# HGRN2 mixer: direct lower-bound gate formula, reordered projections and activation-table phases, batched output norm

A Trainium2 kernel in Tile, reviewed for correctness before it was run.

## The reference

~~~python
import functools
import jax, jax.numpy as jnp
from jax import lax
import numpy as np
D_MODEL = 1024
BATCH = 1
SEQ = 256
DEPTH = 2
N_MIXERS = 2
N_SUB = 3
EPS = 1e-6
HG_KDIM = 128
HG_HEADS = D_MODEL // HG_KDIM
HG_VDIM = D_MODEL // HG_HEADS
HG_F = HG_HEADS * HG_KDIM
HG_CHUNK = 64
GM_FFN = 6 * D_MODEL
GM_HALF = GM_FFN // 2
GM_GROUPS = 8
GM_GDIM = GM_HALF // GM_GROUPS
GM_CHUNK = 128
D_FF = ((8 * D_MODEL // 3 + 127) // 128) * 128
N_HGRN = (DEPTH + 1) // 2
N_GMLP = DEPTH // 2
kernel_name = "hybrid_hgrn2_gmlp_macaron_adaln"
def rms_norm(h, g):
    hf = h.astype(jnp.float32)
    y = hf * lax.rsqrt(jnp.mean(hf * hf, axis=-1, keepdims=True) + EPS)
    return (y * g.astype(jnp.float32)).astype(h.dtype)
def layer_norm(h, g, b):
    hf = h.astype(jnp.float32)
    mu = jnp.mean(hf, axis=-1, keepdims=True)
    d = hf - mu
    y = d * lax.rsqrt(jnp.mean(d * d, axis=-1, keepdims=True) + EPS)
    return (y * g.astype(jnp.float32) + b.astype(jnp.float32)).astype(h.dtype)
def swiglu(h, w_in, w_out):
    a, b = jnp.split(h @ w_in, 2, axis=-1)
    return (jax.nn.silu(a) * b) @ w_out
def hgrn2_mix(h, w_in, w_out, out_norm, lb):
    B, S, _ = h.shape
    f32 = jnp.float32
    proj = h @ w_in
    q, f, i, g = jnp.split(proj, [HG_F, 2 * HG_F, 2 * HG_F + D_MODEL], axis=-1)
    q = jax.nn.silu(q.astype(f32))
    fx = f.astype(f32)
    log_f = jnp.logaddexp(jnp.log(lb), jnp.log1p(-lb) + jax.nn.log_sigmoid(fx))
    k = (1.0 - lb) * jax.nn.sigmoid(-fx)
    nc = S // HG_CHUNK
    def to_chunks(t, d):
        return t.reshape(B, nc, HG_CHUNK, HG_HEADS, d).transpose(1, 0, 3, 2, 4)
    qc = to_chunks(q, HG_KDIM)
    kc = to_chunks(k, HG_KDIM)
    vc = to_chunks(i.astype(f32), HG_VDIM)
    bc = jnp.cumsum(to_chunks(log_f, HG_KDIM), axis=3)
    causal = jnp.tril(jnp.ones((HG_CHUNK, HG_CHUNK), bool))[:, :, None]
    def step(state, inp):
        qb, kb, vb, bb = inp
        o_inter = jnp.einsum('bhtk,bhkv->bhtv', qb * jnp.exp(bb), state)
        diff = bb[:, :, :, None, :] - bb[:, :, None, :, :]
        decay = jnp.exp(jnp.where(causal, diff, -jnp.inf))
        scores = jnp.einsum('bhtk,bhtsk,bhsk->bhts', qb, decay, kb)
        o_intra = jnp.einsum('bhts,bhsv->bhtv', scores, vb)
        b_last = bb[:, :, -1:, :]
        k_dec = kb * jnp.exp(b_last - bb)
        new_state = state * jnp.exp(b_last[:, :, 0, :, None]) + jnp.einsum('bhsk,bhsv->bhkv', k_dec, vb)
        return new_state, o_inter + o_intra
    state0 = jnp.zeros((B, HG_HEADS, HG_KDIM, HG_VDIM), f32)
    _, o = lax.scan(step, state0, (qc, kc, vc, bc))
    o = o.transpose(1, 0, 3, 2, 4).reshape(B, S, HG_HEADS, HG_VDIM)
    gate = jax.nn.silu(g.astype(f32)).reshape(B, S, HG_HEADS, HG_VDIM)
    o = rms_norm(o, out_norm) * gate
    return o.reshape(B, S, D_MODEL).astype(h.dtype) @ w_out
def gmlp_mix(h, w_in, b_in, ln_g, ln_b, w_s, b_s, w_out):
    B, S, _ = h.shape
    z = jax.nn.gelu(h @ w_in + b_in)
    u, v = jnp.split(z, 2, axis=-1)
    v = layer_norm(v, ln_g, ln_b)
    nc = S // GM_CHUNK
    vc = v.reshape(B, nc, GM_CHUNK, GM_GROUPS, GM_GDIM)
    ws = w_s * jnp.tril(jnp.ones((GM_CHUNK, GM_CHUNK), w_s.dtype))[None]
    vm = jnp.einsum('gts,bnsgc->bntgc', ws, vc) + b_s.T[None, None, :, :, None]
    return (u * vm.reshape(B, S, GM_HALF)) @ w_out
def sublayer(x, fn, pre_g, post_g, shift, scale, gate, res_w):
    h = rms_norm(x, pre_g) * (1.0 + scale) + shift
    return x + res_w * gate * rms_norm(fn(h), post_g)
def setup_inputs(seed: int = 0) -> dict:
    key = jax.random.key(seed)
    ks = jax.random.split(key, 24)
    f32 = jnp.float32
    def nrm(k, shape, s):
        return s * jax.random.normal(k, shape, f32)
    return {
        "x": nrm(ks[0], (BATCH, SEQ, D_MODEL), 1.0),
        "c": nrm(ks[1], (BATCH, D_MODEL), 1.0),
        "ada_w": nrm(ks[2], (DEPTH, D_MODEL, 3 * N_SUB * D_MODEL), 0.5 * D_MODEL ** -0.5),
        "ada_b": nrm(ks[3], (DEPTH, 3 * N_SUB * D_MODEL), 0.02),
        "norm_pre": 1.0 + nrm(ks[4], (DEPTH, N_SUB, D_MODEL), 0.02),
        "norm_post": 1.0 + nrm(ks[5], (DEPTH, N_SUB, D_MODEL), 0.02),
        "ffn_w_in": nrm(ks[6], (DEPTH, 2, D_MODEL, 2 * D_FF), D_MODEL ** -0.5),
        "ffn_w_out": nrm(ks[7], (DEPTH, 2, D_FF, D_MODEL), D_FF ** -0.5),
        "hg_w_in": nrm(ks[8], (N_HGRN, D_MODEL, 2 * HG_F + 2 * D_MODEL), D_MODEL ** -0.5),
        "hg_w_out": nrm(ks[9], (N_HGRN, D_MODEL, D_MODEL), D_MODEL ** -0.5),
        "hg_out_norm": 1.0 + nrm(ks[10], (N_HGRN, HG_VDIM), 0.02),
        "hg_lb": nrm(ks[11], (DEPTH + 1, HG_F), 0.1),
        "gm_w_in": nrm(ks[12], (N_GMLP, D_MODEL, GM_FFN), D_MODEL ** -0.5),
        "gm_b_in": nrm(ks[13], (N_GMLP, GM_FFN), 0.02),
        "gm_ln_g": 1.0 + nrm(ks[14], (N_GMLP, GM_HALF), 0.02),
        "gm_ln_b": nrm(ks[15], (N_GMLP, GM_HALF), 0.02),
        "gm_w_s": nrm(ks[16], (N_GMLP, GM_GROUPS, GM_CHUNK, GM_CHUNK), GM_CHUNK ** -0.5),
        "gm_b_s": 1.0 + nrm(ks[17], (N_GMLP, GM_GROUPS, GM_CHUNK), 0.02),
        "gm_w_out": nrm(ks[18], (N_GMLP, GM_HALF, D_MODEL), GM_HALF ** -0.5),
    }
def reference(x, c, ada_w, ada_b, norm_pre, norm_post, ffn_w_in, ffn_w_out,
              hg_w_in, hg_w_out, hg_out_norm, hg_lb,
              gm_w_in, gm_b_in, gm_ln_g, gm_ln_b, gm_w_s, gm_b_s, gm_w_out):
    B = x.shape[0]
    lb_all = jnp.cumsum(jax.nn.softmax(hg_lb.astype(jnp.float32), axis=0), axis=0)
    cond = jax.nn.silu(c)
    for i in range(DEPTH):
        mod = (cond @ ada_w[i] + ada_b[i]).reshape(B, 3 * N_SUB, D_MODEL)[:, :, None, :]
        j = i // N_MIXERS
        if i % N_MIXERS == 0:
            mixer = functools.partial(hgrn2_mix, w_in=hg_w_in[j], w_out=hg_w_out[j],
                                      out_norm=hg_out_norm[j], lb=lb_all[i])
        else:
            mixer = functools.partial(gmlp_mix, w_in=gm_w_in[j], b_in=gm_b_in[j], ln_g=gm_ln_g[j],
                                      ln_b=gm_ln_b[j], w_s=gm_w_s[j], b_s=gm_b_s[j], w_out=gm_w_out[j])
        fns = (functools.partial(swiglu, w_in=ffn_w_in[i, 0], w_out=ffn_w_out[i, 0]),
               mixer,
               functools.partial(swiglu, w_in=ffn_w_in[i, 1], w_out=ffn_w_out[i, 1]))
        res_ws = (0.5, 1.0, 0.5)
        for s in range(N_SUB):
            x = sublayer(x, fns[s], norm_pre[i, s], norm_post[i, s],
                         mod[:, 3 * s], mod[:, 3 * s + 1], mod[:, 3 * s + 2], res_ws[s])
    return x
_drawn_inputs = setup_inputs
def setup_inputs(seed=0):
    import zlib
    import numpy as np
    out = dict(_drawn_inputs(seed))
    spreads = {}
    factors = {'norm_pre': 4.254,
     'norm_post': 5.616,
     'hg_out_norm': 7.929,
     'hg_lb': 8.0,
     'gm_b_in': 8.0,
     'gm_ln_g': 8.0,
     'gm_ln_b': 8.0,
     'gm_b_s': 8.0}
    for name, (base, spread) in spreads.items():
        noise = np.random.default_rng([zlib.crc32(name.encode()), seed]).standard_normal(out[name].shape)
        drawn = base * np.exp(spread * noise) if base else spread * noise
        out[name] = __import__('jax').numpy.asarray(drawn.astype(out[name].dtype))
    for name, factor in factors.items():
        out[name] = (out[name] * factor).astype(out[name].dtype)
    return out
~~~

## The kernel before

This version passed the check below.

Parts that the change does not touch are left out, as marked.

~~~python
from contextlib import ExitStack
import numpy as np
import concourse.bacc as bacc
import concourse.bass as bass
import concourse.tile as tile
from concourse import mybir
from concourse.bass_utils import run_bass_kernel_spmd
F32 = mybir.dt.float32
F32R = mybir.dt.float32r
BF16 = mybir.dt.bfloat16
I32 = mybir.dt.int32
AF = mybir.ActivationFunctionType
ALU = mybir.AluOpType
PSUM = bass.MemoryType.PSUM
P = 128
D = 1024
S = 256
KC = D // P
NT = S // P
DFF = 2816
GH = 3072
EPS = 1e-6
LEVELS = (64, 32, 16, 8, 4, 2, 1)
_INS = ["x", "c", "ada", "adab", "npre", "npost", "wffn", "whg", "onorm", "lb",
        "wgmv", "wgmu", "gbin", "gbinu", "glng", "glnb", "gws", "gbs",
        "ident", "lmask", "rmask", "tmask"]
class Body:
    def __init__(self, ctx, tc, ins, out):
        self.ctx, self.tc, self.nc, self.out = ctx, tc, tc.nc, out
        self.d = dict(zip(_INS, ins))
        pool = lambda name, bufs, **k: ctx.enter_context(tc.tile_pool(name=name, bufs=bufs, **k))
# ... lines 32 to 47 left out
    def after(self, ins, prev):
        if prev is not None:
            self.tc.add_manual_dep(
# ... lines 51 to 54 left out
    def paced(self, ins):
        self.after(ins, self.gate)
        self.gate = None
    def table(self, name):
        t = self.tc.keep_in_program_order(self.nc.scalar.preload_act_table_set(name))
        for u in self.users:
            self.after(t, u)
        self.tbl, self.users = t, []
    def tact(self, out, src, fn, **k):
        ins = self.after(self.nc.scalar.activation(out, src, fn, **k), self.tbl)
        self.users.append(ins)
        return ins
    def rsqrt(self, out, v):
        nc, n = self.nc, v.shape[-1]
        t = lambda tag, dt=F32: self.tiny.tile([P, n], dt, tag=f"{tag}{n}", name=tag)
# ... lines 70 to 85 left out
    def t4(self, n=1024, dt=F32):
        return self.p4.tile([P, 1024], dt, tag="t4", name="t4")[:, 0:n]
    def t2(self, n=512, dt=F32):
        return self.p2.tile([P, 512], dt, tag="t2", name="t2")[:, 0:n]
    def wtile(self, dt=F32R):
        return self.whl.tile([P, 2048], dt, tag="w", name="w")
    def wblock(self, ap, n=2048):
        nc = self.nc
        hi, lo = self.wtile(), self.wtile()
        for h in range(2):
            sl = slice(h * n // 2, (h + 1) * n // 2)
            raw = self.raw.tile([P, 1024], F32, tag="raw", name="raw")[:, 0:n // 2]
# ... lines 98 to 122 left out
    def ada_setup(self):
# ... lines 124 to 126 left out
        self.mod = [self.const.tile([P, 24], F32, name=f"mod{i}") for i in range(6)]
        self.cond = self.const.tile([P, D], F32, name="cond")
        self.ring = 0
    def ada(self, upto):
        nc = self.nc
        while self.ada_next < min(upto, 144):
            i = self.ada_next
            if self.ring and i % 3:
                t = self.p4.tile([P, D], F32, tag="t4", name="ada")
            else:
                t = self.adap.tile([P, D], F32, tag="ada", name="ada")
            self.load(t, self.d["ada"][i])
            junk = self.scr.tile([P, D], BF16, tag="junkv", name="junkv")
# ... lines 140 to 142 left out
    def pre_cols(self, s, k0=0, k1=KC, cols=None):
        nc = self.nc
        self.ada(24 * s + 2 * k1)
        if cols is None:
            cols = (self.cols.tile([P, KC], F32, tag="A", name="A"),
                    self.cols.tile([P, KC], F32, tag="shift", name="shift"))
# ... lines 149 to 156 left out
    def gate_tile(self, s, res_w):
        nc = self.nc
        self.ada(24 * s + 24)
        g = self.cols.tile([P, KC], F32, tag="gate", name="gate")
        nc.vector.tensor_add(g, self.mod[s][:, 16:24], self.adab[:, 24 * s + 16:24 * s + 24])
        nc.vector.scalar_tensor_tensor(g, g, res_w, self.npost[:, s, :], op0=ALU.mult, op1=ALU.mult)
        ps = self.acc.tile([P, 512], F32, tag="acc", name="gps")
        nc.tensor.transpose(ps[0:KC, 0:P], g, self.ident)
        row = self.cols.tile([KC, P], F32, tag="grow", name="grow")
        nc.scalar.copy(row, ps[0:KC, 0:P])
        flat = self.dram.tile([KC, P], F32, tag="gflat", name="gflat")
        nc.gpsimd.dma_start(flat, row)
        G = self.act.tile([P, D], F32, tag="G", name="G")
        nc.gpsimd.dma_start(G, flat.rearrange("k p -> (k p)").unsqueeze(0).to_broadcast([P, D]))
        return G
    def alloc_h(self):
        return (self.act.tile([P, NT, KC, P], F32R, tag="hhi", name="hhi"),
                self.act.tile([P, NT, KC, P], F32R, tag="hlo", name="hlo"))
    def rstd(self, src, second):
        nc = self.nc
        s2 = self.tiny.tile([P, 2], F32, tag="s2", name="s2")
        be = self.tiny.tile([P, 1], F32, tag="be", name="be")
        for h in range(2):
            junk = self.scr.tile([P, 512], BF16, tag="junka", name="junka")
# ... lines 181 to 185 left out
        r = self.tiny.tile([P, 1], F32, tag="r", name="r")
        sq = self.tiny.tile([P, 1], F32, tag="sq", name="sq")
# ... lines 188 to 190 left out
    def prenorm(self, t, hT, A, sh, r):
        nc = self.nc
        xn = self.scr.tile([P, D], F32, tag="xn", name="xn")
        for h in range(2):
# ... lines 195 to 199 left out
            pa = self.yps.tile([P, 512], F32, tag=f"y{t}{h}", name="npa")
# ... lines 201 to 203 left out
            hf = self.scr.tile([P, 512], F32, tag="hf", name="hf")
# ... lines 205 to 212 left out
    def tail(self, t, y, G, mm, nxt, last=False):
        nc = self.nc
        yg = self.scr.tile([P, D], F32, tag="yg", name="yg")
# ... lines 216 to 228 left out
    def y_banks(self):
        return [[self.yps.tile([P, 512], F32, tag=f"y{t}{h}", name=f"y{t}{h}") for h in range(2)]
                for t in range(NT)]
    def out_mm(self, ps, t, h, aT, col, wb, k, start, stop):
        r = [w[:, k * D + h * 512:k * D + (h + 1) * 512] for w in wb]
        self.mm3(ps, [a[:, col, t * P:(t + 1) * P] for a in aT], r, start, stop)
    def proj(self, hT, wbs, n, split=False, kper=4):
        res = [[self.acc.tile([P, 512], F32, tag="acc", name="pps")[:, 0:n] for t in range(NT)] for _ in wbs]
# ... lines 237 to 262 left out
    def unit(self, hT, w, ps=None):
        ps = ps if ps is not None else self.acc.tile([P, 512], F32, tag="acc", name="ups")
# ... lines 265 to 275 left out
    def gtile(self):
        g = self.t4(dt=F32R)
        return [g[:, i * 512:(i + 1) * 512].rearrange("p (k s) -> p k s", k=2) for i in range(2)]
    def out_unit(self, y, gT, wo, first):
# ... lines 280 to 290 left out
    def ffn(self, f, hT, G_fn, pre_next, nxt, bg):
# ... lines 292 to 295 left out
        def post(pa, pb):
            sa, gT = self.t2(), self.gtile()
            self.tact(sa, pa, AF.Silu)
            nc.vector.tensor_mul(sa, sa, pb)
            self.split_ps(*gT, sa.rearrange("p (k s) -> p k s", k=2))
            return gT
        def post_tok(pa, pb):
            gTs = [self.gtile() for _ in range(2)]
            for t in range(NT):
                sa = self.t2()
                self.tact(sa, pa[t], AF.Silu)
                nc.vector.tensor_mul(sa, sa, pb[t])
                ps = self.acc.tile([P, 512], F32, tag="acc", name="tps")
# ... lines 309 to 317 left out
        if f == 0:
            res = [self.acc.tile([P, 512], F32, tag="acc", name="ups") for i in range(4)]
            res += [self.yps.tile([P, 512], F32, tag=f"y{i // 2}{i % 2}", name="ups") for i in range(4)]
            res = [res[i] for i in (0, 4, 1, 5, 2, 6, 3, 7)]
            for kc in range(KC):
# ... lines 323 to 325 left out
                if kc < 7:
                    jobs.sort(key=lambda q: q[2])
                for i, c, u in jobs:
                    c0 = i * 256 + c * P
                    nc.tensor.matmul(res[i][:, c * S:(c + 1) * S], wb[u // 2][:, c0:c0 + P], hT[u % 2][:, :, kc, :],
                                     start=kc + c + u == 0, stop=kc == KC - 1 and c + u == 3)
                if kc == 6:
# ... lines 333 to 341 left out
        for u in range(len(pend), 11):
            pa = self.unit(hT, nb())
            pb = self.unit(hT, nb())
            while len(pend) > 2:
                out()
            pend.append(post(pa, pb))
            if u == 8:
                G = G_fn()
        pre_next()
        self.table("sqrt_and_others")
        wos = [nb(), nb()]
        self.ahead = 1
# ... lines 354 to 356 left out
    def hg_cols(self):
        nc = self.nc
        lbt = self.lbt
        t = lambda name: self.const.tile([P, KC], F32, name=name)
        m, m12 = t("lb_m"), t("lb_m12")
        nc.vector.tensor_max(m12, lbt[:, 1, :], lbt[:, 2, :])
        nc.vector.tensor_max(m, m12, lbt[:, 0, :])
        e = self.const.tile([P, 3, KC], F32, name="lb_e")
        e2 = self.const.tile([P, 2, KC], F32, name="lb_e2")
        nc.vector.tensor_sub(e, lbt, m.unsqueeze(1).to_broadcast([P, 3, KC]))
        nc.vector.tensor_sub(e2, lbt[:, 1:3, :], m12.unsqueeze(1).to_broadcast([P, 2, KC]))
        self.act_exp(e, e)
        self.act_exp(e2, e2)
        sm = self.const.tile([P, 2, KC], F32, name="lb_s")
        nc.vector.tensor_add(sm[:, 0, :], e[:, 0, :], e[:, 1, :])
        nc.vector.tensor_add(sm[:, 0, :], sm[:, 0, :], e[:, 2, :])
        nc.vector.tensor_add(sm[:, 1, :], e2[:, 0, :], e2[:, 1, :])
        self.tact(sm, sm, AF.Ln)
        self.loglb, self.log1mlb, self.ldiff = t("loglb"), t("log1mlb"), t("ldiff")
        nc.vector.tensor_sub(self.loglb, lbt[:, 0, :], m)
        nc.vector.tensor_sub(self.loglb, self.loglb, sm[:, 0, :])
        nc.vector.tensor_sub(self.log1mlb, m12, m)
        nc.vector.tensor_add(self.log1mlb, self.log1mlb, sm[:, 1, :])
        nc.vector.tensor_sub(self.log1mlb, self.log1mlb, sm[:, 0, :])
        nc.vector.tensor_sub(self.ldiff, self.log1mlb, self.loglb)
    def act_exp(self, out, src, **k):
        return self.tact(out, src, AF.Exp, **k)
    def hgrn(self, hT, G_fn, pre_next, nxt, bg):
        nc, tc = self.nc, self.tc
        self.pace(bg, 9)
        state = {}
        self.ahead = 2
        H4 = 1024
        nb = self.next_block
        def feat(out):
            wb = [nb(), nb()]
            for pr in range(2):
                ps = self.acc.tile([P, 512], F32, tag="acc", name="fps")
                for hd in range(2):
                    c0 = (2 * pr + hd) * P
                    o = ps[:, hd * S:(hd + 1) * S]
                    for kc in range(KC):
                        k = kc % 4
                        self.mm3f(o, [u[:, k * 512 + c0:k * 512 + c0 + P] for u in wb[kc // 4]],
                                  [a[:, :, kc, :] for a in hT], kc == 0, kc == KC - 1)
                    if hd == 0:
                        yield
                out(pr, ps)
                yield
        def tok(out):
            ps = [self.acc.tile([P, 512], F32, tag="acc", name="tps") for t in range(NT)]
            for b in range(2):
                w = nb()
                for t in range(NT):
# ... lines 411 to 414 left out
                    if b == 1:
                        out(t, ps[t])
                    yield
        def gate_f(hb, pr, z):
            L = self.adap.tile([P, 512], F32, tag="ada", name="L")
            c = slice(512 * pr, 512 * pr + 512)
            k, nk, b = kn[hb][:, c], kn[hb][:, H4:][:, c], bq[hb][:, c]
            nc.scalar.activation(L, z, AF.Abs)
            self.act_exp(L, L, scale=-1.0)
            self.tact(L, L, AF.Ln, bias=1.0)
            nc.vector.scalar_tensor_tensor(b, z, 0.0, L, op0=ALU.min, op1=ALU.subtract)
            nc.vector.scalar_tensor_tensor(nk, z, 0.0, L, op0=ALU.max, op1=ALU.add)
            hs = [(4 * hb + 2 * pr + i, slice(i * S, (i + 1) * S)) for i in range(2)]
            col = lambda a, h: a[:, h:h + 1]
            for h, sl in hs:
                nc.scalar.activation(L[:, sl], b[:, sl], AF.Abs, bias=col(self.ldiff, h))
            for h, sl in hs:
                nc.scalar.activation(b[:, sl], b[:, sl], AF.Relu, bias=col(self.ldiff, h))
            self.act_exp(L, L, scale=-1.0)
            self.tact(L, L, AF.Ln, bias=1.0)
            for h, sl in hs:
                nc.vector.scalar_tensor_tensor(b[:, sl], b[:, sl], col(self.loglb, h), L[:, sl],
                                               op0=ALU.add, op1=ALU.add)
                nc.vector.tensor_tensor_scan(b[:, sl], self.rmask, b[:, sl], 0.0, ALU.mult, ALU.add)
            for h, sl in hs:
                self.act_exp(k[:, sl], nk[:, sl], scale=-1.0, bias=col(self.log1mlb, h))
                nc.vector.scalar_tensor_tensor(nk[:, sl], nk[:, sl], col(self.log1mlb, h), b[:, sl],
                                               op0=ALU.subtract, op1=ALU.add)
        def attn(hb, bank, res):
            k, nk, b, q = kn[hb][:, 0:H4], kn[hb][:, H4:], bq[hb][:, 0:H4], bq[hb][:, H4:]
            St = self.t4()
            for u in range(2):
                ps = bank()
# ... lines 448 to 450 left out
                nc.vector.tensor_mul(St[:, 512 * u:512 * u + 512].rearrange("p (i t) -> p i t", i=4),
                                     ps.rearrange("p (i t) -> p i t", i=4),
                                     self.ident.unsqueeze(1).to_broadcast([P, 4, P]))
            yield
            merge = []
            def merged(last):
# ... lines 457 to 463 left out
            for li, h in enumerate(LEVELS):
                X = self.t4()
                r = lambda a: a.rearrange("p (n u s) -> p n u s", u=2, s=h)
                Xv, bv, qv, nv = r(X), r(b), r(q), r(nk)
                ref = bv[:, :, 0, h - 1:h].to_broadcast([P, H4 // (2 * h), h])
                lhs = X
                if h > 1:
                    nc.vector.tensor_sub(Xv[:, :, 0, :], ref, nv[:, :, 0, :])
                if h == 64:
                    self.act_exp(Xv[:, :, 0, :], Xv[:, :, 0, :])
                    self.act_exp(Xv[:, :, 1, :], bv[:, :, 1, :])
                else:
                    nc.vector.tensor_sub(Xv[:, :, 1, :], bv[:, :, 1, :], ref)
                    if h == 1:
                        self.act_exp(Xv[:, :, 1, :], Xv[:, :, 1, :])
                        lhs = k
                    else:
                        self.act_exp(X, X)
                last = nc.vector.tensor_mul(Xv[:, :, 1, :], Xv[:, :, 1, :], qv[:, :, 1, :])
                merged(last)
                pv = bank()
                for i in range(8):
                    c = slice(i * P, (i + 1) * P)
                    rhs = X[:, c].rearrange("p (n u s) -> p n u s", u=2, s=h)[:, :, 1, :]
                    score = nc.tensor.matmul(pv[:, i * 64:(i + 1) * 64].rearrange("p (n s) -> p n s", s=h),
                                     lhs[:, c], rhs, start=True, stop=True)
                merge.append((h, li, pv))
                self.gate = score
                if h == 64:
                    r4 = lambda a: a.rearrange("p (h c s) -> p h c s", h=4, c=4)
                    Z = self.t4()
                    Z4, X4, b4, n4, q4 = r4(Z), r4(X), r4(b), r4(nk), r4(q)
                    el = self.tiny.tile([P, 4, 2], F32, tag="el", name="el")
                    self.act_exp(el, b4[:, :, 1:3, 63])
                    nc.vector.tensor_sub(Z4[:, :, 1, :], b4[:, :, 1, 63:64].to_broadcast([P, 4, 64]), n4[:, :, 1, :])
                    self.act_exp(Z4[:, :, 1, :], Z4[:, :, 1, :])
                    self.act_exp(Z4[:, :, 2, :], b4[:, :, 2, :])
                    nc.vector.tensor_mul(Z4[:, :, 2, :], Z4[:, :, 2, :], q4[:, :, 2, :])
                    for hd in range(4):
                        for c in (0, 3):
                            nc.scalar.activation(Z4[:, hd, c, :], X4[:, hd, c, :], AF.Copy,
                                                 scale=el[:, hd, c // 3:c // 3 + 1])
                    zp = bank()
                    for hd in range(4):
                        nc.tensor.matmul(zp[:, hd * P:(hd + 1) * P], Z[:, hd * S:hd * S + P],
                                         Z[:, hd * S + P:hd * S + S], start=True, stop=True)
                    S10 = self.t2()
                    nc.scalar.copy(S10, zp)
                yield
            merged(None)
            for u in range(2):
                ops = bank().rearrange("p (t h v) -> p t h v", t=NT, h=2)
                for t in range(NT):
                    for hd in range(2):
                        hl = 2 * u + hd
                        c0 = (4 * hb + hl) * P
                        if t == 1:
                            nc.tensor.matmul(ops[:, t, hd, :], S10[:, hl * P:(hl + 1) * P], v[:, 0, c0:c0 + P],
                                             start=True, stop=False)
                        nc.tensor.matmul(ops[:, t, hd, :], St[:, hl * S + t * P:hl * S + (t + 1) * P],
                                         v[:, t, c0:c0 + P], start=t == 0, stop=True)
                res.append(ops)
            yield
        def finish(hb, ops, sqrt=False):
            ss = self.tiny.tile([P, 8], F32, tag="ss8", name="ss8")
            o4 = [o.rearrange("p t h v -> p (t h) v") for o in ops]
            for u in range(2):
                for i in range(4):
                    junk = self.scr.tile([P, 512], BF16, tag="junka", name="junka")
                    nc.scalar.activation(junk[:, 0:P], o4[u][:, i, :], AF.Square, accum_out=ss[:, 4 * u + i:4 * u + i + 1])
            nc.vector.tensor_scalar(ss, ss, 1.0 / P, EPS, op0=ALU.mult, op1=ALU.add)
            r = self.tiny.tile([P, 8], F32, tag="r8", name="r8")
            if sqrt:
                self.tact(ss, ss, AF.Sqrt)
                nc.vector.reciprocal(r, ss)
            else:
                self.rsqrt(r, ss)
            for u in range(2):
                pair = 2 * hb + u
                on = self.t2().rearrange("p (i v) -> p i v", i=4)
                for i in range(4):
                    t, c0 = i // 2, (2 * pair + i % 2) * P
                    nc.vector.scalar_tensor_tensor(on[:, i, :], o4[u][:, i, :], r[:, 4 * u + i:4 * u + i + 1],
                                                   gg[:, t, c0:c0 + P], op0=ALU.mult, op1=ALU.mult)
                ps = self.acc.tile([P, 512], F32, tag="acc", name="ots")
                for i in range(4):
                    c0 = (i % 2) * S + (i // 2) * P
                    nc.tensor.transpose(ps[:, c0:c0 + P], on[:, i, :], self.ident)
                if not oall:
                    oall.extend([self.wtile() for _ in range(2)])
                oT = [o[:, 512 * pair:512 * pair + 512] for o in oall]
                nc.scalar.activation(oT[0], ps, AF.Copy, scale=self.onorm)
                nc.vector.scalar_tensor_tensor(oT[1], ps, self.onorm, oT[0], op0=ALU.mult, op1=ALU.subtract)
                oTs.append([o.rearrange("p (h s) -> p h s", h=2) for o in oT])
        ybank = {"i": 0}
        def bank_y():
            i = ybank["i"]
            ybank["i"] += 1
            return self.yps.tile([P, 512], F32, tag=f"y{i // 2 % 2}{i % 2}", name="ab")
        def bank_a():
            return self.acc.tile([P, 512], F32, tag="acc", name="ab")
        def g_silu(g):
            o = gg[:, :, g * 512:(g + 1) * 512]
            self.tact(o, o, AF.Silu)
        def once(fn):
            fn()
            return
            yield
        def run(*gens):
            for gen in gens:
                for _ in gen:
                    pass
        def zip_steps(a, b, lead):
            b = list(b)
            def step():
                while b:
                    if next(b[0], a) is not a:
                        break
                    b.pop(0)
            for _ in range(lead):
                step()
            for _ in a:
                step()
            self.gate = None
            run(*b)
        wg = [[nb(), nb()], [nb(), nb()]]
        pg = self.proj(hT, wg, 512, split=True)
        gg = self.wtile(F32).rearrange("p (t c) -> p t c", t=NT)
        v = self.wtile(F32).rearrange("p (t c) -> p t c", t=NT)
        for t in range(NT):
            self.tact(gg[:, t, 0:512], pg[0][t], AF.Silu)
            nc.scalar.copy(v[:, t, 0:512], pg[1][t])
        kn, bq = [], [self.wtile(F32), self.wtile(F32)]
        qs = lambda hb, pr: bq[hb][:, H4 + 512 * pr:H4 + 512 * pr + 512]
        run(feat(lambda pr, ps: self.tact(qs(0, pr), ps, AF.Silu)))
        kn.append(self.wtile(F32))
        self.table("natural_log_exp_and_others")
        self.hg_cols()
        run(feat(lambda pr, ps: gate_f(0, pr, ps)))
        def q1_silu():
            self.table("silu_and_others")
            self.tact(bq[1][:, H4:], bq[1][:, H4:], AF.Silu)
            self.table("natural_log_exp_and_others")
        self.ahead = 1
        kn.append(self.wtile(F32))
        ops, oTs = [[], []], []
        zip_steps(attn(0, bank_y, ops[0]), [
            feat(lambda pr, ps: nc.scalar.copy(qs(1, pr), ps)), once(q1_silu),
            feat(lambda pr, ps: gate_f(1, pr, ps)),
            tok(lambda t, ps: nc.scalar.copy(v[:, t, 512:], ps))], 5)
        G = G_fn()
        self.ahead = 1
        oall = []
        y = None
        def outs():
            finish(0, ops[0])
            yield
            y = self.y_banks()
            state["y"] = y
            for i in range(2):
                wo = nb()
                for k in range(2):
                    for t in range(NT):
                        for h in range(2):
                            self.out_mm(y[t][h], t, h, oTs[i], k, wo, k, i + k == 0, False)
                    yield
        zip_steps(attn(1, bank_a, ops[1]), [
            tok(lambda t, ps: nc.scalar.copy(gg[:, t, 512:], ps)), outs()], 0)
        y = state["y"]
        self.table("silu_and_others")
        g_silu(1)
        pre_next()
        self.table("sqrt_and_others")
        finish(1, ops[1], True)
        wos = [nb()]
        self.ahead = 1
        wos.append(nb())
        def mm(t, h):
            for i in range(2):
                for k in range(2):
# ... lines 644 to 646 left out
    def gmlp(self, hT, G_fn, pre_next, nxt, bg):
        nc, tc = self.nc, self.tc
        N = 512
        st = self.const.tile([P, NT, 6, 6], F32, name="st")
        nb = self.next_block
        self.ahead = 0
        def bcast(t, name, c0):
            self.load(t, self.d[name][:, c0:c0 + N].to_broadcast([P, N]))
            return t
        def gelu(o, ps, bb):
            nc.vector.tensor_add(o, ps, bb)
            self.tact(o, o, AF.Gelu_apprx_tanh)
        v, vt = [], []
        self.pace(bg, 30, 6)
        for j in range(6):
            if j == 0:
                bbs = [bcast(self.t2(N), "gbin", N * i) for i in range(2)]
                pvs = self.proj(hT, [[nb(), nb()], [nb(), nb()]], N, split=True)
            elif j > 1:
                bbs[j % 2] = bcast(self.t2(N), "gbin", N * j)
                pvs[j % 2], = self.proj(hT, [[nb(), nb()]], N)
            if j % 2 == 0:
                vt.append(self.wtile(F32))
                v.append(vt[-1].rearrange("p (g t c) -> p g t c", g=2, t=2))
            for t in range(NT):
                o = v[-1][:, j % 2, t, :]
                gelu(o, pvs[j % 2][t], bbs[j % 2])
                nc.vector.bn_stats(st[:, t, j, :], o)
        G = G_fn()
        wst = self.wtile(F32)
        ws, tmask = wst[:, 0:D].rearrange("p (g t) -> p g t", g=8), wst[:, D:D + P]
        self.load(ws, self.d["gws"])
# ... lines 679 to 684 left out
        lcol = self._load("glnb", [P, 24])
        add = self.wtile(F32)
        wsum = lambda g: add[:, g * P:(g + 1) * P]
        bsb = lambda g: add[:, D + g * P:D + (g + 1) * P]
        self.load(add[:, D:], self.d["gbs"].to_broadcast([P, D]))
        for i in range(2):
            ps = self.acc.tile([P, 512], F32, tag="acc", name="wps")
            nc.tensor.matmul(ps, ones, wst[:, 512 * i:512 * (i + 1)], start=True, stop=True)
            nc.scalar.copy(add[:, 512 * i:512 * (i + 1)], ps)
        mv = self.const.tile([P, NT, 2], F32, name="mv")
        rr = self.const.tile([P, NT], F32, name="rr")
        nm = self.const.tile([P, NT], F32, name="nm")
        for t in range(NT):
            nc.vector.bn_aggr(mv[:, t, :], st[:, t])
            ve = self.tiny.tile([P, 1], F32, tag="v", name="v")
            nc.vector.tensor_scalar(ve, mv[:, t, 1:2], EPS, None, op0=ALU.add)
            self.rsqrt(rr[:, t:t + 1], ve)
            nc.vector.scalar_tensor_tensor(nm[:, t:t + 1], mv[:, t, 0:1], -1.0, rr[:, t:t + 1],
                                           op0=ALU.mult, op1=ALU.mult)
        y = self.y_banks()
        pend, done = [], 0
        pus = [self.unit(hT, nb())]
        for u in range(12):
            if u < 11:
                pus.append(self.unit(hT, nb()))
            pu = pus.pop(0)
            gT = self.gtile()
            z, m = self.t2(), self.t2()
            vps = self.acc.tile([P, 512], F32, tag="acc", name="vps")
            for k in range(2):
                c = 2 * u + k
                g, j, c0 = c // 3, c // 4, (c % 4) * P
                if c % 4 == 0:
                    for t in range(NT):
                        o = v[j // 2][:, j % 2, t, :]
                        nc.scalar.activation(o, o, AF.Identity, scale=rr[:, t:t + 1], bias=nm[:, t:t + 1])
                for t in range(NT):
                    nc.tensor.matmul(vps[:, k * S + t * P:k * S + (t + 1) * P], v[j // 2][:, j % 2, t, c0:c0 + P],
                                     ws[:, g, :], start=True, stop=True)
                self.tact(z[:, k * S:(k + 1) * S], pu[:, k * S:(k + 1) * S], AF.Gelu_apprx_tanh,
                          bias=bcol[:, c:c + 1])
                shift = self.bcp.tile([P, P], F32, tag="bc", name="bc")
                nc.vector.scalar_tensor_tensor(shift, wsum(g), lcol[:, c:c + 1], bsb(g), op0=ALU.mult, op1=ALU.add)
                mk = m[:, k * S:(k + 1) * S].rearrange("p (t s) -> p t s", t=NT)
                nc.vector.scalar_tensor_tensor(mk, vps[:, k * S:(k + 1) * S].rearrange("p (t s) -> p t s", t=NT),
                                               gcol[:, c:c + 1], shift.unsqueeze(1).to_broadcast([P, NT, P]),
                                               op0=ALU.mult, op1=ALU.add)
            nc.vector.tensor_mul(m, m, z)
            self.split_ps(*gT, m.rearrange("p (k s) -> p k s", k=2))
            pend.append(gT)
            if len(pend) > 3 or u < 9 and len(pend) > 1:
                self.out_unit(y, pend.pop(0), nb(), done == 0)
                done += 1
        pre_next()
        self.table("sqrt_and_others")
        wos = [nb(), nb()]
        self.ahead = 1
# ... lines 742 to 744 left out
    def start(self):
# ... lines 746 to 748 left out
        row = self.scr.tile([1, D + P], F32, tag="xn", name="row")
        self.load(row[:, 0:D], self.d["c"])
        self.x = [self.const.tile([P, D], F32, name=f"x{t}") for t in range(NT)]
# ... lines 752 to 758 left out
        for h in range(2):
            hs = slice(512 * h, 512 * h + 512)
            ps = self.acc.tile([P, 512], F32, tag="acc", name="cps")
# ... lines 762 to 765 left out
        s2 = self.tiny.tile([P, 2], F32, tag="s2", name="s2")
        r = self.tiny.tile([P, 2], F32, tag="r2", name="r")
        xn = [self.scr.tile([P, D], F32, tag=n, name=n) for n in ("xn", "yg")]
        for t in range(NT):
            nc.vector.tensor_tensor_reduce(xn[t], self.x[t], self.x[t], 1.0, 0.0, ALU.mult, ALU.add, s2[:, t:t + 1])
        v = self.tiny.tile([P, 2], F32, tag="v2", name="v")
# ... lines 772 to 775 left out
        for h in range(2):
            hs = slice(512 * h, 512 * h + 512)
            for t in range(NT):
# ... lines 779 to 782 left out
                ps = self.yps.tile([P, 512], F32, tag=f"y{t}{h}", name="xps")
# ... lines 784 to 789 left out
        self.c0 = (self.cols.tile([P, KC], F32, tag="A", name="A"),
                   self.cols.tile([P, KC], F32, tag="shift", name="shift"))
        self.ab1 = self.tiny.tile([P, KC], F32, tag="ab1", name="ab1")
        nc.vector.tensor_scalar(self.ab1, self.adab[:, 1:16:2], 1.0, None, op0=ALU.add)
        self.ring = 1
    def late_consts(self):
        self.npost = self._load("npost", [P, 6, KC])
        self.lbt = self._load("lb", [P, 3, KC])
        self.lmask = self._load("lmask", [P, 7, 64], I32)
        self.rmask = self._load("rmask", [P, S])
        self.onorm = self._load("onorm", [P, 1])
    def first_h(self, kc):
        nc = self.nc
        self.ada(2 * kc + 2)
        A, sh = self.c0
        m, c = self.mod[0], slice(kc, kc + 1)
        nc.vector.tensor_add(sh[:, c], m[:, 2 * kc:2 * kc + 1], self.adab[:, 2 * kc:2 * kc + 1])
        nc.vector.scalar_tensor_tensor(A[:, c], m[:, 2 * kc + 1:2 * kc + 2], self.ab1[:, c], self.npre[:, 0, c],
                                       op0=ALU.add, op1=ALU.mult)
        hf = self.scr.tile([P, 512], F32, tag="hf", name="hf")[:, 0:S]
        nc.scalar.activation(hf, self.xnT[:, kc, :], AF.Identity, bias=sh[:, c], scale=A[:, c])
        hf = hf.rearrange("p (t s) -> p t s", t=NT)
        nc.scalar.copy(self.hT[0][:, :, kc, :], hf)
        nc.vector.tensor_sub(self.hT[1][:, :, kc, :], hf, self.hT[0][:, :, kc, :])
    def run(self):
        nc, d = self.nc, self.d
        self.blocks, self.blk, self.ready, self.ahead = [], 0, [], 0
# ... lines 817 to 821 left out
        subs = ["ffn0", "hg", "ffn1", "ffn2", "gm", "ffn3"]
        tables = {"f": "silu_and_others", "h": "silu_and_others", "g": "gelu_apprx_tanh_and_others"}
        bgs = {"ffn0": 46, "hg": 64, "ffn1": 92, "ffn2": 118, "gm": 138, "ffn3": 144}
        for s, kind in enumerate(subs):
# ... lines 826 to 832 left out
            def nxt(t, s=s, st=st):
                if s == 5:
                    return
                r = self.rstd([self.x[t][:, 0:512], self.x[t][:, 512:D]], None)
                if t == 0:
                    st["h"] = self.alloc_h()
                else:
                    self.table(tables[subs[s + 1][0]])
                self.prenorm(t, st["h"], *st["cols"], r)
                self.hT = st["h"]
# ... lines 843 to 848 left out
    def _load(self, name, shape, dt=F32):
        t = self.const.tile(shape, dt, name=name)
        self.load(t, self.d[name])
        return t
def _masks():
    lm = np.zeros((P, 7, 64), np.int32)
    s = np.arange(P)[:, None]
    j = np.arange(64)[None, :]
    for i, h in enumerate(LEVELS):
        lm[:, i, :] = (s // (2 * h) == j // h) & (s % (2 * h) < h)
    rm = np.ones((P, S), np.float32)
    rm[:, ::64] = 0.0
    tm = (np.arange(P)[:, None] <= np.arange(P)[None, :]).astype(np.float32)
    return np.eye(P, dtype=np.float32), lm, rm, tm
def _blk(w, rows, cols):
    r0, nr = rows
    c0, ncol = cols
    return w[r0:r0 + nr, c0:c0 + ncol].reshape(nr // P, P, ncol).transpose(1, 0, 2).reshape(P, -1)
def _layout(i):
    a = {k: np.asarray(v) for k, v in i.items()}
    L = {}
# ... lines 870 to 883 left out
    for f in range(4):
        wi, wo = a["ffn_w_in"][f // 2, f % 2], a["ffn_w_out"][f // 2, f % 2]
        outs = [_blk(wo, (256 * u, 256), (0, D)) for u in range(11)]
        unit = lambda u: [_blk(wi, (0, D), (c0 + 256 * u, 256)) for c0 in (0, DFF)]
        bl, pend = [], []
        if f == 0:
            for k in range(KC):
                bl.append(np.concatenate([wi[P * k:P * k + P, c0 + 256 * u:c0 + 256 * u + 256]
                                          for u in range(4) for c0 in (0, DFF)], axis=1))
            pend = [0, 1, 2, 3]
        else:
            bl += [_blk(wi, (512 * h, 512), (c0, 512)) for c0 in (0, DFF) for h in range(2)]
            pend = [0, 1]
        for u in range(len(pend), 11):
            bl += unit(u)
            while len(pend) > 2:
                bl.append(outs[pend.pop(0)])
            pend.append(u)
        wf.append(np.stack(bl + [outs[u] for u in pend]))
    L["wffn"] = np.stack(wf)
    hw, ho = a["hg_w_in"][0], a["hg_w_out"][0]
    bl = []
    for c0 in (3072, 2048, 0, 1024, 512, 1536, 2560, 3584):
        bl += [_blk(hw, (512 * h, 512), (c0, 512)) for h in range(2)]
    bl += [_blk(ho, (256 * u, 256), (0, D)) for u in range(4)]
    L["whg"] = np.stack(bl)
    L["onorm"] = a["hg_out_norm"].reshape(P, 1)
    L["lb"] = a["hg_lb"].reshape(3, KC, P).transpose(2, 0, 1)
    gi, go = a["gm_w_in"][0], a["gm_w_out"][0]
    L["wgmv"] = np.stack([_blk(gi, (512 * h, 512), (GH + 512 * j, 512)) for j in range(6) for h in range(2)])
    bl, pend = [], []
    for u in range(12):
        bl += [_blk(gi, (0, D), (256 * i, 256)) for i in ((0, 1) if u == 0 else (u + 1,) if u < 11 else ())]
        pend.append(u)
        if len(pend) > 3 or u < 9 and len(pend) > 1:
            bl.append(_blk(go, (256 * pend.pop(0), 256), (0, D)))
    L["wgmu"] = np.stack(bl + [_blk(go, (256 * u, 256), (0, D)) for u in pend])
    cols = lambda a: a.reshape(24, P).T
    L["gbin"] = a["gm_b_in"][:, GH:].reshape(1, GH)
    L["gbinu"] = cols(a["gm_b_in"][0, :GH])
# ... lines 924 to 929 left out
def kernel(**inputs):
    L = _layout(inputs)
    nc = bacc.Bacc("TRN2", target_bir_lowering=False, num_devices=1)
    arrays, args = {}, []
    for n in _INS:
        arrays[f"in_{n}"] = L[n]
        args.append(nc.dram_tensor(f"in_{n}", L[n].shape, mybir.dt.from_np(L[n].dtype), kind="ExternalInput").ap())
    out = nc.dram_tensor("out_0", (NT, P, D), F32, kind="ExternalOutput").ap()
    with tile.TileContext(nc) as tc:
        with ExitStack() as ctx:
            Body(ctx, tc, args, out).run()
    r = run_bass_kernel_spmd(nc, [arrays], core_ids=[0])
    return r.results[0]["out_0"].reshape(1, S, D)
~~~

## The change

The change shortens the HGRN2 sublayer. The log forget gate is computed as `Ln(oml * sigmoid + lb)` with per-partition scale and bias, replacing the softplus-style log-add-exp. Both halves of the output gate and both halves of q go through Silu before attention starts, so fewer activation-table switches are needed, and the value projections fill the gaps in attention instead. The per-head output norm becomes one Square, one gate multiply and one reduce per pair of heads, and `_layout` reorders the weight blocks to match.

~~~diff
--- before.py
+++ after.py
@@ -371,15 +371,17 @@
         nc.vector.tensor_add(sm[:, 0, :], e[:, 0, :], e[:, 1, :])
         nc.vector.tensor_add(sm[:, 0, :], sm[:, 0, :], e[:, 2, :])
         nc.vector.tensor_add(sm[:, 1, :], e2[:, 0, :], e2[:, 1, :])
         self.tact(sm, sm, AF.Ln)
-        self.loglb, self.log1mlb, self.ldiff = t("loglb"), t("log1mlb"), t("ldiff")
-        nc.vector.tensor_sub(self.loglb, lbt[:, 0, :], m)
-        nc.vector.tensor_sub(self.loglb, self.loglb, sm[:, 0, :])
+        self.lb, self.oml, self.log1mlb = t("lb"), t("oml"), t("log1mlb")
+        nc.vector.tensor_sub(self.lb, lbt[:, 0, :], m)
+        nc.vector.tensor_sub(self.lb, self.lb, sm[:, 0, :])
         nc.vector.tensor_sub(self.log1mlb, m12, m)
         nc.vector.tensor_add(self.log1mlb, self.log1mlb, sm[:, 1, :])
         nc.vector.tensor_sub(self.log1mlb, self.log1mlb, sm[:, 0, :])
-        nc.vector.tensor_sub(self.ldiff, self.log1mlb, self.loglb)
+        self.act_exp(self.oml, self.log1mlb)
+        self.act_exp(self.lb, self.lb)
+        nc.vector.tensor_scalar(self.lb, self.lb, 1e-37, None, op0=ALU.max)
     def act_exp(self, out, src, **k):
         return self.tact(out, src, AF.Exp, **k)
     def hgrn(self, hT, G_fn, pre_next, nxt, bg):
         nc, tc = self.nc, self.tc
@@ -425,17 +427,11 @@
             nc.vector.scalar_tensor_tensor(b, z, 0.0, L, op0=ALU.min, op1=ALU.subtract)
             nc.vector.scalar_tensor_tensor(nk, z, 0.0, L, op0=ALU.max, op1=ALU.add)
             hs = [(4 * hb + 2 * pr + i, slice(i * S, (i + 1) * S)) for i in range(2)]
             col = lambda a, h: a[:, h:h + 1]
+            self.act_exp(b, b)
             for h, sl in hs:
-                nc.scalar.activation(L[:, sl], b[:, sl], AF.Abs, bias=col(self.ldiff, h))
-            for h, sl in hs:
-                nc.scalar.activation(b[:, sl], b[:, sl], AF.Relu, bias=col(self.ldiff, h))
-            self.act_exp(L, L, scale=-1.0)
-            self.tact(L, L, AF.Ln, bias=1.0)
-            for h, sl in hs:
-                nc.vector.scalar_tensor_tensor(b[:, sl], b[:, sl], col(self.loglb, h), L[:, sl],
-                                               op0=ALU.add, op1=ALU.add)
+                self.tact(b[:, sl], b[:, sl], AF.Ln, scale=col(self.oml, h), bias=col(self.lb, h))
                 nc.vector.tensor_tensor_scan(b[:, sl], self.rmask, b[:, sl], 0.0, ALU.mult, ALU.add)
             for h, sl in hs:
                 self.act_exp(k[:, sl], nk[:, sl], scale=-1.0, bias=col(self.log1mlb, h))
                 nc.vector.scalar_tensor_tensor(nk[:, sl], nk[:, sl], col(self.log1mlb, h), b[:, sl],
@@ -525,27 +521,29 @@
                 res.append(ops)
             yield
         def finish(hb, ops, sqrt=False):
             ss = self.tiny.tile([P, 8], F32, tag="ss8", name="ss8")
-            o4 = [o.rearrange("p t h v -> p (t h) v") for o in ops]
+            r = self.tiny.tile([P, 8], F32, tag="r8", name="r8")
+            og = self.t4()
             for u in range(2):
-                for i in range(4):
-                    junk = self.scr.tile([P, 512], BF16, tag="junka", name="junka")
-                    nc.scalar.activation(junk[:, 0:P], o4[u][:, i, :], AF.Square, accum_out=ss[:, 4 * u + i:4 * u + i + 1])
+                o3 = ops[u].rearrange("p t h v -> p (t h) v")
+                sq = self.t2().rearrange("p (i v) -> p i v", i=4)
+                nc.scalar.activation(sq, o3, AF.Square)
+                c0 = 2 * (2 * hb + u) * P
+                nc.vector.tensor_mul(og[:, 512 * u:512 * u + 512].rearrange("p (t c) -> p t c", t=NT),
+                                     ops[u].rearrange("p t h v -> p t (h v)"), gg[:, :, c0:c0 + 2 * P])
+                nc.vector.reduce_sum(ss[:, 4 * u:4 * u + 4], sq, axis=mybir.AxisListType.X)
             nc.vector.tensor_scalar(ss, ss, 1.0 / P, EPS, op0=ALU.mult, op1=ALU.add)
-            r = self.tiny.tile([P, 8], F32, tag="r8", name="r8")
             if sqrt:
                 self.tact(ss, ss, AF.Sqrt)
                 nc.vector.reciprocal(r, ss)
             else:
                 self.rsqrt(r, ss)
             for u in range(2):
                 pair = 2 * hb + u
-                on = self.t2().rearrange("p (i v) -> p i v", i=4)
+                on = og[:, 512 * u:512 * u + 512].rearrange("p (i v) -> p i v", i=4)
                 for i in range(4):
-                    t, c0 = i // 2, (2 * pair + i % 2) * P
-                    nc.vector.scalar_tensor_tensor(on[:, i, :], o4[u][:, i, :], r[:, 4 * u + i:4 * u + i + 1],
-                                                   gg[:, t, c0:c0 + P], op0=ALU.mult, op1=ALU.mult)
+                    nc.vector.tensor_scalar(on[:, i, :], on[:, i, :], r[:, 4 * u + i:4 * u + i + 1], None, op0=ALU.mult)
                 ps = self.acc.tile([P, 512], F32, tag="acc", name="ots")
                 for i in range(4):
                     c0 = (i % 2) * S + (i // 2) * P
                     nc.tensor.transpose(ps[:, c0:c0 + P], on[:, i, :], self.ident)
@@ -561,15 +559,10 @@
             ybank["i"] += 1
             return self.yps.tile([P, 512], F32, tag=f"y{i // 2 % 2}{i % 2}", name="ab")
         def bank_a():
             return self.acc.tile([P, 512], F32, tag="acc", name="ab")
-        def g_silu(g):
-            o = gg[:, :, g * 512:(g + 1) * 512]
-            self.tact(o, o, AF.Silu)
-        def once(fn):
-            fn()
-            return
-            yield
+        def once(gen):
+            yield next(gen)
         def run(*gens):
             for gen in gens:
                 for _ in gen:
                     pass
@@ -588,30 +581,28 @@
             run(*b)
         wg = [[nb(), nb()], [nb(), nb()]]
         pg = self.proj(hT, wg, 512, split=True)
         gg = self.wtile(F32).rearrange("p (t c) -> p t c", t=NT)
-        v = self.wtile(F32).rearrange("p (t c) -> p t c", t=NT)
         for t in range(NT):
-            self.tact(gg[:, t, 0:512], pg[0][t], AF.Silu)
-            nc.scalar.copy(v[:, t, 0:512], pg[1][t])
-        kn, bq = [], [self.wtile(F32), self.wtile(F32)]
+            for g in range(2):
+                self.tact(gg[:, t, 512 * g:512 * g + 512], pg[g][t], AF.Silu)
+        kn, bq = [self.wtile(F32)], [self.wtile(F32), self.wtile(F32)]
         qs = lambda hb, pr: bq[hb][:, H4 + 512 * pr:H4 + 512 * pr + 512]
-        run(feat(lambda pr, ps: self.tact(qs(0, pr), ps, AF.Silu)))
-        kn.append(self.wtile(F32))
         self.table("natural_log_exp_and_others")
         self.hg_cols()
         run(feat(lambda pr, ps: gate_f(0, pr, ps)))
-        def q1_silu():
-            self.table("silu_and_others")
-            self.tact(bq[1][:, H4:], bq[1][:, H4:], AF.Silu)
-            self.table("natural_log_exp_and_others")
+        self.table("silu_and_others")
+        for hb in range(2):
+            run(feat(lambda pr, ps: self.tact(qs(hb, pr), ps, AF.Silu)))
+        self.table("natural_log_exp_and_others")
         self.ahead = 1
         kn.append(self.wtile(F32))
+        v = self.wtile(F32).rearrange("p (t c) -> p t c", t=NT)
         ops, oTs = [[], []], []
+        val = lambda i: tok(lambda t, ps: nc.scalar.copy(v[:, t, 512 * i:512 * i + 512], ps))
+        fill = val(1)
         zip_steps(attn(0, bank_y, ops[0]), [
-            feat(lambda pr, ps: nc.scalar.copy(qs(1, pr), ps)), once(q1_silu),
-            feat(lambda pr, ps: gate_f(1, pr, ps)),
-            tok(lambda t, ps: nc.scalar.copy(v[:, t, 512:], ps))], 5)
+            feat(lambda pr, ps: gate_f(1, pr, ps)), val(0), once(fill)], 3)
         G = G_fn()
         self.ahead = 1
         oall = []
         y = None
@@ -626,13 +617,10 @@
                     for t in range(NT):
                         for h in range(2):
                             self.out_mm(y[t][h], t, h, oTs[i], k, wo, k, i + k == 0, False)
                     yield
-        zip_steps(attn(1, bank_a, ops[1]), [
-            tok(lambda t, ps: nc.scalar.copy(gg[:, t, 512:], ps)), outs()], 0)
+        zip_steps(attn(1, bank_a, ops[1]), [fill, outs()], 0)
         y = state["y"]
-        self.table("silu_and_others")
-        g_silu(1)
         pre_next()
         self.table("sqrt_and_others")
         finish(1, ops[1], True)
         wos = [nb()]
@@ -902,9 +890,9 @@
         wf.append(np.stack(bl + [outs[u] for u in pend]))
     L["wffn"] = np.stack(wf)
     hw, ho = a["hg_w_in"][0], a["hg_w_out"][0]
     bl = []
-    for c0 in (3072, 2048, 0, 1024, 512, 1536, 2560, 3584):
+    for c0 in (3072, 3584, 1024, 0, 512, 1536, 2048, 2560):
         bl += [_blk(hw, (512 * h, 512), (c0, 512)) for h in range(2)]
     bl += [_blk(ho, (256 * u, 256), (0, D)) for u in range(4)]
     L["whg"] = np.stack(bl)
     L["onorm"] = a["hg_out_norm"].reshape(P, 1)
~~~

## The check

The check is the build for the chip, then a run in the instruction-level simulator with its race detector on. The run must end, and the outputs must be finite and agree with the reference within bounds. The ways it can end:

A. it passes
B. a data race: two accesses to the same memory (SBUF, PSUM or DRAM) that nothing orders, a PSUM bank conflict among them
C. a semaphore race: a wait that different increments can meet, or an increment or clear that is not ordered with a wait and can change what the wait sees
D. deadlock or hang: instructions wait on each other for ever, whether the build finds the cycle, the simulator stops, or the run times out
E. NaN or inf turns up in an output or on the way
F. wrong values: finite, but they differ from the reference by more than the check allows
G. a read of memory that was never written or still holds another tile's data, or an access out of bounds
H. the build refuses the kernel: no space, an operand or instruction that the hardware rules do not allow, or a check of the builder such as low-precision accumulation
I. the chip stops the program with an error

## The review, before the run

**Weight order.** The kernel now consumes g0, g1, f0, q0, q1, f1, v0, v1. `_layout` gives (3072, 3584, 1024, 0, 512, 1536, 2048, 2560), which matches.

**Filler steps.** `attn` yields 9 times and reads `v` just before the ninth. By then the filler has taken 3 lead steps plus 8.
- `feat` needs 4 steps, `val(0)` 4 and `once(fill)` 1, so `v[:, :, 0:512]` is written in time.
- `fill` resumes in the second `zip_steps` and finishes its 3 remaining steps before `attn(1)` reads the upper half of `v`.
- `once` yields one `next(gen)` and ends, so the generator is resumed correctly.

**PSUM.** `fill` holds one `acc` bank open across `G_fn()` and two at the first level of `attn(1)`. The old code also held two during the early levels of `attn(1)`. With four yps banks, at most four remain for `acc`. If `acc` has all four, at least two stay free for the St pair, then for `pv` and `zp`, and `zp` is drained by the S10 copy. This is tight but not cyclic.

**SBUF slots in `whl`.** Live long tiles are gg, kn0, kn1, bq0, bq1 and v: six, as before. `og` takes a t4 slot and is freed by the transposes.

**`finish`.** Index i = 2t + h in `og` agrees with `ops` and with `gg[:, :, c0:c0 + 2 * P]`. `reduce_sum` gives [P,4] from [P,4,128]. Multiplying by the gate before `r` is the same mathematics.

**Numerics.** `exp(log_sigmoid)` is in (0,1]. With hg_lb scaled to about 0.8 standard deviation, lb is far from 0, so `Ln` of `oml*s + lb` is well conditioned. The [128,1] scale and bias operands are legal for an ACTIVATE (Trainium skill, "ScalarE: Activation LUTs"). Exp and Ln share the active table set.

**Least trusted place: the new column tiles in `hg_cols`.**
- They are made by `t = lambda name: self.const.tile([P, KC], F32, name=name)`, with no tag, so the name is the tag and tiles of one tag share slots.
- The code relies on this. `_load` assigns every constant to the same variable `t` and separates them only by `name=name`. `mod{i}` and `x{t}` are numbered for the same reason.
- The change adds `t("lb")`. `late_consts` already has `self.lbt = self._load("lb", [P, 3, KC])`, in the same `const` pool under the same name.
- The old names were loglb, log1mlb, ldiff, lb_m, lb_m12, lb_e, lb_e2 and lb_s. None of them was plain "lb".
- The pool's declaration is not shown. A pool of persistent constants with one name each points to one buffer per tag.

So `self.lb` needs the slot that `lbt` holds. Its first write is `nc.vector.tensor_sub(self.lb, lbt[:, 0, :], m)`, and that instruction also reads `lbt`. The slot is granted at the first write, after the release of `lbt`. The release waits for every accessor of `lbt`, which includes this same instruction. The instruction therefore waits on itself. More buffers elsewhere, or different timing, do not help.

The scheduler would find no runnable order and report a slot deadlock at build, before any simulation. A distinct name, such as "lbv", removes the cycle. It would be harmless if `const` had two buffers per tag, which would double the space of every constant, including the [P, 1024] residual tiles.

Chances: A 9%, B 1%, C 1%, D 82%, E 1%, F 2%, G 2%, H 2%, I 0%.

Forecast: D

## The result

The version deadlocked.

~~~text
DeadlockException: Deadlock detected!
Tile lb_2502 (needed by I-2505, InstTensorTensor from kernel.py::376) is waiting for a slot of tag 'lb' (without tag= or offset=, a tile's tag is its name) of pool 'const' (bufs=1); all of that tag's slots are held by lb_790.
Tile fps_2951 (needed by I-2952, InstMatmult from kernel.py::273) is waiting for a slot of tag 'acc' of pool 'acc' (bufs=4); all of that tag's slots are held by fps_2718, fps_2768, fps_2838, fps_2888.
Tile raw_3196 (needed by I-3197, InstDMACopy from kernel.py::47) is waiting for a slot of tag 'raw' (without tag= or offset=, a tile's tag is its name) of pool 'raw' (bufs=4); all of that tag's slots are held by raw_2943, raw_2947, raw_3132, raw_3136.
If the tiles on a line above must be live at the same time, raise bufs= for their tag or give some of them another tag.
  line 926, in kernel: with tile.TileContext(nc) as tc:
~~~

## The repair

A later version passed the same check. Against the failing version:

~~~diff
--- before.py
+++ after.py
@@ -366,19 +366,19 @@
         nc.vector.tensor_sub(e, lbt, m.unsqueeze(1).to_broadcast([P, 3, KC]))
         nc.vector.tensor_sub(e2, lbt[:, 1:3, :], m12.unsqueeze(1).to_broadcast([P, 2, KC]))
         self.act_exp(e, e)
         self.act_exp(e2, e2)
         sm = self.const.tile([P, 2, KC], F32, name="lb_s")
         nc.vector.tensor_add(sm[:, 0, :], e[:, 0, :], e[:, 1, :])
         nc.vector.tensor_add(sm[:, 0, :], sm[:, 0, :], e[:, 2, :])
         nc.vector.tensor_add(sm[:, 1, :], e2[:, 0, :], e2[:, 1, :])
         self.tact(sm, sm, AF.Ln)
-        self.lb, self.oml, self.log1mlb = t("lb"), t("oml"), t("log1mlb")
+        self.lb, self.oml, self.log1mlb = t("lbound"), t("oml"), t("log1mlb")
         nc.vector.tensor_sub(self.lb, lbt[:, 0, :], m)
         nc.vector.tensor_sub(self.lb, self.lb, sm[:, 0, :])
         nc.vector.tensor_sub(self.log1mlb, m12, m)
         nc.vector.tensor_add(self.log1mlb, self.log1mlb, sm[:, 1, :])
         nc.vector.tensor_sub(self.log1mlb, self.log1mlb, sm[:, 0, :])
         self.act_exp(self.oml, self.log1mlb)
         self.act_exp(self.lb, self.lb)
         nc.vector.tensor_scalar(self.lb, self.lb, 1e-37, None, op0=ALU.max)
     def act_exp(self, out, src, **k):
~~~

## Why

The cause is one name in `hg_cols`. The changed line `self.lb, self.oml, self.log1mlb = t("lb"), t("oml"), t("log1mlb")` allocates through `t = lambda name: self.const.tile([P, KC], F32, name=name)`. No tag is given, so the name is the tag. `late_consts` has already taken that tag in the same pool with `self.lbt = self._load("lb", [P, 3, KC])`. The message confirms all of this: tag 'lb', pool 'const', `bufs=1`.

In code order the holder comes first. `lb_790` is the table of raw `hg_lb` values, loaded by `late_consts`. `lb_2502`, the new `self.lb`, is made later, in `hg_cols`.

A tile takes its slot at its first write. For `self.lb` that is `nc.vector.tensor_sub(self.lb, lbt[:, 0, :], m)`. The repair's hunk starts at line 366, and counting down from there puts this statement on line 376, the line the message gives for I-2505.

The same statement is also a read of `lbt`, the last one in the printed code. The slot comes back only when every accessor of `lbt` has run, and I-2505 is one of them. So I-2505 needs a slot that cannot be freed until I-2505 has run. This circle has one instruction in it. Neither timing nor more buffers in other pools can open it.

The other two lines of the message concern later tiles. `self.act_exp(self.lb, self.lb)` and the `AF.Ln` in `gate_f` with `bias=col(self.lb, h)` cannot run without `self.lb`. Both go through `tact` and join `self.users`. The next `self.table("silu_and_others")` must follow every user (`for u in self.users:`), so the Silu reads of the q projections are blocked behind it. `feat` keeps asking for `acc` banks in the meantime, and four `fps` tiles hold all four slots. That agrees with the q tiles being stuck undrained. The message does not say which trips the four belong to, and `mm3f` is not printed, so the tile numbers are not assigned here.

The line for `raw` concerns weight staging. It fits matmuls that have stopped consuming blocks, but `wblock` is only partly printed and the exact link is not settled.

The repair changes `t("lb")` to `t("lbound")` and nothing else. `self.lb` then has its own tag and slot, line 376 can run while `lbt` is live, and the `acc` and `raw` waits went away with it. This is a cure: the two tiles really are live together, and now each has storage.

The repaired version keeps the new gate formula, the batched norm in `finish`, the projection order, the `once(fill)` split and the new `_layout` order, and it passes the check. None of those had to change to end the deadlock. Raising `bufs` for the tag, as the message offers, was not run.

## On a chip

No harm could reach a chip from this version, because the slot deadlock was raised on leaving `with tile.TileContext(nc) as tc:` and no program was produced. This rests on the tool message; nothing shown says what would happen if the two tiles were forced into one slot.

## The review in hindsight

The review was right, and its letter matches. The deciding step was to treat a name as an allocation key: "with no tag, so the name is the tag and tiles of one tag share slots". It then looked for the new name `lb` among the names already used in `const`. That turned up `_load("lb", [P, 3, KC])` in `late_consts`, far from the changed lines.

It also did not stop at the shared slot. It saw that the first write of `self.lb` reads `lbt`, which makes a certain circle out of what might have been a mere wait for an old tile.

The pool's declaration was left out of the printed code. The review said so and inferred one buffer per tag from how the constants are named; the message's `bufs=1` bears this out.

It did not foresee the `acc` and `raw` waits. They are downstream of the first, as the one-name repair shows. Its step counts for the filler and its reading of the `acc` banks are consistent with the pass of the repaired version.

## What to carry to other kernels

Where a pool takes a tile's name as its tag, a new name is an allocation decision: compare it with every name already used in that pool, including those built by helpers such as `_load`. In a pool with one buffer per tag, look at the instruction that first writes the second tile; if it reads the first tile, it waits on itself. When a deadlock message lists several tiles, look for the wait that closes on its own before resizing the other pools: here one rename cleared all three.
